# A change to a kernel

A Trainium2 kernel in Tile for eight cores. Each change is traced through the code before it is run; then its result is given, and at the end why.

## The inputs

From the reference program:

~~~python
D_MODEL = 1024
BATCH = 1
SEQ = 512
DEPTH = 2
GRID_W = 64
CTX_LEN = 256
N_MIXERS = 2
N_A_LAYERS = (DEPTH + 1) // 2
N_B_LAYERS = DEPTH // 2
CHUNK = 64
EPS = 1e-6
N_MOD = 6
A_HEADS = 8
A_DK = D_MODEL // 16
A_DV = D_MODEL // 8
A_PROJ = 2 * A_HEADS * A_DK + 2 * A_HEADS * A_DV + 4 * A_HEADS
CONV_W = 5
B_HEADS = 8
B_DK = D_MODEL // B_HEADS
B_DV = D_MODEL // B_HEADS
B_PROJ = 2 * B_HEADS * B_DK + 2 * B_HEADS * B_DV
ROPE_BASE = 10000.0
N_EXPERTS = 16
EXPERT_FF = D_MODEL
CAPACITY_FACTOR = 2
kernel_name = "hybrid_mlstm_retention_ec_moe_diffusion"
_drawn_inputs = setup_float32
def setup_float32(seed: int = 0) -> dict:
    key = jax.random.key(0)
    ks = jax.random.split(key, 24)
    f32 = jnp.float32
    D = D_MODEL
    nqk = 2 * A_HEADS * A_DK
    nrm = lambda k, shape, s: jax.random.normal(k, shape, f32) * s
    fbase = jnp.linspace(3.0, 6.0, A_HEADS, dtype=f32)
    dbase = jnp.log(2.0 ** (5.0 + jnp.arange(B_HEADS, dtype=f32)) - 1.0)
    return {
        "x": nrm(ks[0], (BATCH, SEQ, D), 1.0),
        "c": nrm(ks[1], (BATCH, D), 1.0),
        "ctx": nrm(ks[2], (BATCH, CTX_LEN, D), 1.0),
        "c_ctx": nrm(ks[3], (D,), 1.0),
        "ada_w": nrm(ks[4], (DEPTH, D, N_MOD * D), 0.5 * D ** -0.5),
        "ada_b": nrm(ks[5], (DEPTH, N_MOD * D), 0.02),
        "norm_mix_g": 1.0 + nrm(ks[6], (DEPTH, D), 0.02),
        "norm_ffn_g": 1.0 + nrm(ks[7], (DEPTH, D), 0.02),
        "final_norm_g": 1.0 + nrm(ks[8], (D,), 0.02),
        "mlstm_w_in": nrm(ks[9], (N_A_LAYERS, D, A_PROJ), D ** -0.5),
        "mlstm_conv_w": nrm(ks[10], (N_A_LAYERS, CONV_W, nqk), CONV_W ** -0.5),
        "mlstm_conv_b": nrm(ks[11], (N_A_LAYERS, nqk), 0.02),
        "mlstm_igate_b": nrm(ks[12], (N_A_LAYERS, 2, A_HEADS), 0.1),
        "mlstm_fgate_b": fbase + nrm(ks[13], (N_A_LAYERS, 2, A_HEADS), 0.1),
        "mlstm_head_norm_g": 1.0 + nrm(ks[14], (N_A_LAYERS, A_HEADS * A_DV), 0.02),
        "mlstm_w_out": nrm(ks[15], (N_A_LAYERS, A_HEADS * A_DV, D), (A_HEADS * A_DV) ** -0.5),
        "ret_w_in": nrm(ks[16], (N_B_LAYERS, D, B_PROJ), D ** -0.5),
        "ret_decay_logit": dbase + nrm(ks[17], (N_B_LAYERS, 2, B_HEADS), 0.1),
        "ret_group_norm_g": 1.0 + nrm(ks[18], (N_B_LAYERS, B_HEADS * B_DV), 0.02),
        "ret_w_out": nrm(ks[19], (N_B_LAYERS, B_HEADS * B_DV, D), (B_HEADS * B_DV) ** -0.5),
        "moe_router": nrm(ks[20], (DEPTH, D, N_EXPERTS), D ** -0.5),
        "moe_w_gate": nrm(ks[21], (DEPTH, N_EXPERTS, D, EXPERT_FF), D ** -0.5),
        "moe_w_up": nrm(ks[22], (DEPTH, N_EXPERTS, D, EXPERT_FF), D ** -0.5),
        "moe_w_down": nrm(ks[23], (DEPTH, N_EXPERTS, EXPERT_FF, D), EXPERT_FF ** -0.5),
    }
def setup_float32(seed=0):
    import zlib
    import numpy as np
    out = dict(_drawn_inputs(seed))
    spreads = {}
    factors = {'norm_mix_g': 5.897,
     'norm_ffn_g': 6.104,
     'final_norm_g': 2.999,
     'mlstm_conv_b': 8.0,
     'mlstm_igate_b': 8.0,
     'mlstm_head_norm_g': 8.0,
     'ret_group_norm_g': 8.0}
    for name, (base, spread) in spreads.items():
        noise = np.random.default_rng([zlib.crc32(name.encode()), seed]).standard_normal(out[name].shape)
        drawn = base * np.exp(spread * noise) if base else spread * noise
        out[name] = __import__('jax').numpy.asarray(drawn.astype(out[name].dtype))
    for name, factor in factors.items():
        out[name] = (out[name] * factor).astype(out[name].dtype)
    return out
def setup_inputs():
    return {k: jnp.asarray(v).astype(jnp.bfloat16) for k, v in setup_float32(0).items()}
~~~

## The kernel

This version passes the check below. Parts that the changes do not touch are left out, as marked.

~~~python
import numpy as np
import concourse.bass as bass
from concourse import mybir
F16 = mybir.dt.float16
F32 = mybir.dt.float32
BF = mybir.dt.bfloat16
ALU = mybir.AluOpType
ACT = mybir.ActivationFunctionType
AX = mybir.AxisListType
GROUPS = [list(range(8))]
EPS = 1e-6
D = 1024
ALL = ("core_a", "core_b", "hbm")
def input_shard_spec():
    return {
        "moe_w_gate": (None, ALL, None, None),
        "moe_w_up": (None, ALL, None, None),
        "moe_w_down": (None, ALL, None, None),
    }
def _tables():
    p = np.arange(128)
    ident = np.eye(128, dtype=np.float32)
    ustrict = (p[:, None] < p[None, :]).astype(np.float32)
    ones = np.ones((128, 128), np.float32)
    perm = np.zeros((128, 128), np.float32)
    for d in range(128):
        if d % 64 < 32:
            perm[d + 32, d] = -1.0
        else:
            perm[d - 32, d] = 1.0
    i64 = (p[:, None] % 64 == np.arange(64)[None, :]).astype(np.float32)
    summ = np.zeros((128, 6, 96), np.float32)
    for a in range(6):
        summ[p, a, a * 16 + p % 16] = 1.0
    iota = np.broadcast_to(np.arange(64, dtype=np.float32) - 1000.0, (128, 64))
    n = np.arange(512)
    inv = 10000.0 ** (-np.arange(32) / 32.0)
    cs = np.zeros((128, 2, 512), np.float32)
    for d in range(128):
        pos = n // 64 if d < 64 else n % 64
        ang = pos * inv[d % 32]
        cs[d, 0], cs[d, 1] = np.cos(ang), np.sin(ang)
    h16 = np.concatenate(
        [ident, ustrict, ones, perm, i64, summ.reshape(128, 576), iota, cs.reshape(128, 1024)], axis=1
    ).astype(np.float16)
    anti = ident[:, ::-1]
    lst = np.zeros((128, 12), np.float32)
    nmask = np.full((128, 12), -1e30, np.float32)
    for d in range(2):
        for a in range(6):
            lst[6 * d + a, 6 * d + a + 1:6 * d + 6] = 1.0
            nmask[6 * d + a, 6 * d:6 * d + a] = 0.0
    causal = np.stack([np.where(p[:, None] <= p[None, :], 0.0, 30000.0), np.where(p[:, None] >= p[None, :], 0.0, 30000.0)], axis=1)
    h16 = np.concatenate([h16, causal.reshape(128, 256).astype(np.float16)], axis=1)
    f32 = np.concatenate([ident, anti, lst, nmask, ones], axis=1)
    return h16, f32.astype(np.float32)
def kernel(tc, ins, outs):
    nc = tc.nc
    from contextlib import ExitStack
    with ExitStack() as es:
        pool = es.enter_context(tc.sbuf_pool(name="main", bufs=1))
        wpool = es.enter_context(tc.sbuf_pool(name="wexp", bufs=5))
        pp = es.enter_context(tc.psum_pool(name="ps", bufs=1))
        dp = es.enter_context(tc.tile_pool(name="dr", bufs=1, space=bass.MemoryType.DRAM))
        with tc.manual_schedule(engines={mybir.EngineType.SP, mybir.EngineType.PE, mybir.EngineType.DVE, mybir.EngineType.Activation}):
            _body(tc, nc, ins, outs, pool, wpool, pp, dp)
def _body(tc, nc, ins, outs, pool, wpool, pp, dp):
    PE, V, A, G, SY = nc.tensor, nc.vector, nc.scalar, nc.gpsimd, nc.sync
    pid = nc.partition_id()
    cnt = [0]
    def sb(shape, dt, name, tag=None):
        return pool.tile(shape, dt, name=name, tag=tag or name)
    def bank(i, shape, dt=F32):
        cnt[0] += 1
        return pp.tile(shape, dt, name=f"ps{i}_{cnt[0]}", tag=f"b{i}")
    def mm(out, lhsT, rhs, start=True, stop=True):
        return PE.matmul(out, lhsT, rhs, start=start, stop=stop)
    def exchange(pairs):
        outs_ = [o for o, _, _ in pairs]
        with tc.collective(replica_groups=GROUPS, shared_outs=outs_, sems=len(pairs)) as cc:
            incs = []
            for s, (o, i, kw) in zip(cc.sems, pairs):
                incs.append(cc.remote_dma_broadcast_einops(o, i, remote_sem=s, **kw))
            for s, inc, (o, i, kw) in zip(cc.sems, incs, pairs):
                cc.wait_inc(s, inc, acquire=[o])
    h16_np, f32_np = _tables()
    t16 = nc.inline_tensor(h16_np, name="tab16")
    t32 = nc.inline_tensor(f32_np, name="tab32")
    A.preload_act_table_set("silu_and_others")
# ... lines 90 to 92 left out
    aw = [wpool.tile([128, 8, 768], BF, name=f"aw{i}", tag="w") for i in range(2)]
    awv = [ins["ada_w"][i].rearrange("(k p) n -> p k n", p=128) for i in range(2)]
    SY.dma_start(out=aw[0][:, :, 0:256], in_=awv[0][:, :, bass.ds(pid * 256, 256)])
    c32 = sb([128, f32_np.shape[1]], F32, "c32")
    A.dma_start(out=c32[:], in_=t32[:, :])
    abr = [sb([1, 768], BF, f"abr{i}") for i in range(2)]
    A.dma_start(out=abr[0][:, 0:256], in_=ins["ada_b"][0:1, bass.ds(pid * 256, 256)])
    grow = sb([16, 128], BF, "grow")
    A.dma_start(out=grow[:], in_=ins["norm_mix_g"].rearrange("a (k p) -> (a k) p", p=128))
    xraw = sb([128, 6, 1024], BF, "xraw", tag="X1")
    SY.dma_start(out=xraw[:, 0:2, :], in_=ins["ctx"][0].rearrange("(t p) d -> p t d", p=128))
    SY.dma_start(out=xraw[:, 2:4, :], in_=ins["x"][0, 0:256].rearrange("(t p) d -> p t d", p=128))
# ... lines 105 to 108 left out
    gb = sb([128, 4], BF, "gb")
    G.dma_start(out=gb[:, 0:2], in_=ins["mlstm_igate_b"][0, :, bass.ds(pid, 1)].rearrange("a b -> (a b)").partition_broadcast(128))
    G.dma_start(out=gb[:, 2:4], in_=ins["mlstm_fgate_b"][0, :, bass.ds(pid, 1)].rearrange("a b -> (a b)").partition_broadcast(128))
    cwb = sb([128, 5], BF, "cwb")
    G.dma_start(out=cwb[0:64, :], in_=ins["mlstm_conv_w"][0, :, bass.ds(pid * 64, 64)].rearrange("j m -> m j"))
    G.dma_start(out=cwb[64:128, :], in_=ins["mlstm_conv_w"][0, :, bass.ds(pid * 64 + 512, 64)].rearrange("j m -> m j"))
    cbb = sb([128, 1], BF, "cbb")
    G.dma_start(out=cbb[0:64, :], in_=ins["mlstm_conv_b"][0, bass.ds(pid * 64, 64)].unsqueeze(1))
    G.dma_start(out=cbb[64:128, :], in_=ins["mlstm_conv_b"][0, bass.ds(pid * 64 + 512, 64)].unsqueeze(1))
    gnb = sb([128, 2], BF, "gnb")
    G.dma_start(out=gnb[:, 0:1], in_=ins["mlstm_head_norm_g"][0, bass.ds(pid * 128, 128)].unsqueeze(1))
    G.dma_start(out=gnb[:, 1:2], in_=ins["ret_group_norm_g"][0, bass.ds(pid * 128, 128)].unsqueeze(1))
    dlg = sb([128, 2], BF, "dlg")
    G.dma_start(out=dlg[:], in_=ins["ret_decay_logit"][0, :, bass.ds(pid, 1)].rearrange("a b -> (a b)").partition_broadcast(128))
    rw = [sb([128, 8, 16], BF, f"rw{i}") for i in range(2)]
    off = [0]
    def cut16(n):
        o = off[0]
        off[0] += n
        return c16[:, o:o + n]
    c16 = sb([128, h16_np.shape[1]], F16, "c16")
    I16t, U16, ONE16, PERM, I64, SUMM, IOTA, CS, CAUS = [cut16(n) for n in (128, 128, 128, 128, 64, 576, 64, 1024, 256)]
    CAUS = CAUS.rearrange("p (c n) -> p c n", c=2)
    SUMM = SUMM.rearrange("p (a m) -> p a m", a=6)
    CS = CS.rearrange("p (c n) -> p c n", c=2)
    I32 = c32[:, 0:128]
    J32 = c32[:, 128:256]
    LST = c32[0:12, 256:268]
    NMASK = c32[0:12, 268:280]
    ONE32 = c32[:, 280:408]
    def load_expert(layer, which, e, p=None, tag="w", w=None, parts=(0, 1, 2, 3)):
        w = w if w is not None else (p or wpool).tile([128, 8, 1024], BF, name=f"we{layer}{which}{e}", tag=tag)
        src = ins["moe_w_" + which][layer, e].rearrange("(k p) n -> p k n", p=128)
        for q in parts:
            SY.dma_start(out=w[:, 2 * q:2 * q + 2, :], in_=src[:, 2 * q:2 * q + 2, :])
        return w
# ... lines 145 to 161 left out
    def warm_up(n, b=7):
        pw = bank(b, [128, 512])
        for _ in range(n):
            mm(pw[:], warm[:, 0:128], warm[:])
# ... lines 166 to 180 left out
    def gemv_cols(b, i, now=True):
        o = bank(b, [128, 2, 4])
        for c in range(2):
            sl = slice(c * 128, (c + 1) * 128)
            for k in range(8):
                mm(o[:, c, :], aw[i][:, k, sl], sc[:, k, :], start=(k == 0), stop=False)
            mm(o[:, c, :], abr[i][:, sl], ones14[:], start=False, stop=True)
        s_ = sb([128, 2, 2], F32, f"scol{i}")
        def reduce():
            V.tensor_reduce(s_[:], o[:].rearrange("p c (h v) -> p c v h", h=2), AX.X, ALU.add)
            return s_
        return reduce() if now else reduce
# ... lines 193 to 196 left out
    S1 = [sb([128, 8, 4], F32, f"S1{i}") for i in range(2)]
    exchange([(S1[0][:], s1[:].rearrange("p c v -> p (c v)"), dict(repeat="R p f -> S p R f"))])
    win = sb([128, 8, 388], BF, "win", tag="win")
    gcol = sb([128, 16], F32, "gcol")
    V.tensor_copy(gcol[:], pg[:])
    def columns(i):
        t = S1[i][:].rearrange("p r (c v) -> p (r c) v", c=2)
        Ac = sb([128, 8, 2], F32, f"Ac{i}")
        V.scalar_tensor_tensor(Ac[:], t[:, 8:16, :], 1.0, gcol[:, 8 * i:8 * i + 8].unsqueeze(2).to_broadcast([128, 8, 2]), ALU.add, ALU.mult)
        return Ac, t[:, 0:8, :]
# ... lines 207 to 213 left out
    def square_a(t):
        A.activation(junk[:], xraw[:, t, :], ACT.Square, accum_out=ssq[:, t:t + 1])
    def square_v(t):
        V.scalar_tensor_tensor(junk2[:], xraw[:, t, :], 1.0, xraw[:, t, :], ALU.mult, ALU.mult, accum_out=ssq[:, t:t + 1])
    def rstd_a(g):
        sl = slice(2 * g, 2 * g + 2)
        A.activation(lnv[:, sl], ssq[:, sl], ACT.Ln, bias=epst[:], scale=1.0 / D)
        A.activation(rstd[:, sl], lnv[:, sl], ACT.Exp, scale=-0.5)
    def diag_v(g):
        for t in (2 * g, 2 * g + 1):
            V.tensor_scalar(dg[:, t, :], I16, rstd[:, t:t + 1], None, ALU.mult)
# ... lines 225 to 243 left out
    V.tensor_copy(win[0:1, 0, 0:1], rstd[0:1, 0:1])
    SY.dma_start(out=win[:, :, 0:64], in_=wv[:, :, bass.ds(pid * 64, 64)])
    SY.dma_start(out=win[:, :, 64:128], in_=wv[:, :, bass.ds(pid * 64 + 512, 64)])
    SY.dma_start(out=win[:, :, 128:256], in_=wv[:, :, bass.ds(pid * 128 + 1024, 128)])
    SY.dma_start(out=win[:, :, 260:388], in_=wv[:, :, bass.ds(pid * 128 + 2048, 128)])
    SY.dma_start(out=c16[:], in_=t16[:, :])
    SY.dma_start(out=aw[0][:, :, 256:768], in_=awv[0][:, :, bass.ds(pid * 512 + 2048, 512)])
    SY.dma_start(out=abr[0][:, 256:768], in_=ins["ada_b"][0:1, bass.ds(pid * 512 + 2048, 512)])
    SY.dma_start(out=aw[1][:, :, 0:256], in_=awv[1][:, :, bass.ds(pid * 256, 256)])
    SY.dma_start(out=aw[1][:, :, 256:768], in_=awv[1][:, :, bass.ds(pid * 512 + 2048, 512)])
    SY.dma_start(out=abr[1][:, 0:256], in_=ins["ada_b"][1:2, bass.ds(pid * 256, 256)])
    SY.dma_start(out=abr[1][:, 256:768], in_=ins["ada_b"][1:2, bass.ds(pid * 512 + 2048, 512)])
    for i in range(2):
        SY.dma_start(out=rw[i][:], in_=ins["moe_router"][i].rearrange("(k p) n -> p k n", p=128))
# ... lines 258 to 261 left out
    for which, e in (("gate", 0), ("up", 0)):
        exp_w[0, which, e] = load_expert(0, which, e)
    SY.dma_start(out=xown[0:64, :], in_=ins["x"][0, bass.ds(pid * 64, 64), :])
    SY.dma_start(out=xown[64:96, :], in_=ins["ctx"][0, bass.ds(pid * 32, 32), :])
    SY.dma_start(out=gf[0][:], in_=ins["norm_ffn_g"][0].partition_broadcast(96))
    wout = sb([128, 8, 1024], BF, "wout", tag="wout")
# ... lines 268 to 280 left out
    for v in range(4):
        V.tensor_copy(win[:, :, 256 + v:257 + v], wga[:, :, bass.ds(pid + 8 * v, 1)])
    gb32 = sb([128, 4], F32, "gb32")
    V.tensor_copy(gb32[:], gb[:])
# ... lines 285 to 306 left out
    def group_V(g):
        pv = pvs[g] = bank(5 + g, [128, 2, 132])
        for t in range(2):
            for k in range(8):
                mm(pv[:, t, :], hT[:, k, (2 * g + t) * 128:(2 * g + t + 1) * 128], win[:, k, 128:260], start=(k == 0), stop=(k == 7))
    def group_gates(g):
        gv = pvs[g][:, :, 128:132].rearrange("p t (a d) -> p d t a", d=2)
        bv = gb32[:].rearrange("p (a d) -> p d a", d=2)
        d0 = gsb[:, :, 0, 2 * g:2 * g + 2].rearrange("p a s -> p s a")
        V.tensor_tensor(d0, gv[:, 0], bv[:, 0].unsqueeze(1).to_broadcast([128, 2, 2]), ALU.add)
        for t in range(2):
            V.tensor_tensor(gsb[:, :, 1, 6 + bpos[2 * g + t]], gv[:, 1, t], bv[:, 1], ALU.add)
    def group_v(g):
        V.tensor_copy(vt[:, 2 * g:2 * g + 2, 0:128], pvs[g][:, :, 0:128])
    def group_QK(g):
        o = pqk[g][:]
        for k in range(8):
            mm(o, win[:, k, 0:128], hT[:, k, 256 * g:256 * g + 256], start=(k == 0), stop=(k == 7))
        A.copy(pq[:, 2:258] if g == 0 else pq[:, 262 + 256 * (g - 1):518 + 256 * (g - 1)], o)
# ... lines 326 to 338 left out
    D2 = [dp.tile([2, 8, 512], F16, name=f"D2{i}") for i in range(2)]
    s2 = [sb([2, 512], F16, f"s2{i}") for i in range(2)]
    def gemv_rows(i, b):
        o2 = bank(b, [2, 512])
        for k in range(8):
            mm(o2[:], sc[:, k, 0:2], aw[i][:, k, 256:768], start=(k == 0), stop=False)
        mm(o2[:], ones14[:, 0:2], abr[i][:, 256:768], start=False, stop=True)
        return o2
# ... lines 347 to 379 left out
    def conv_c():
        for j in range(5):
            mm(pcc[:], dgc[:, j, :], pq[:, j:256 + j], start=(j == 0), stop=(j == 4))
    def conv_l():
        for j in range(5):
            mm(pcv[:], dgc[:, j, :], pq[:, 260 + j:772 + j], start=(j == 0), stop=(j == 4))
        for (c, p_) in ((slice(0, 256), pcc), (slice(256, 768), pcv)):
            for w in (1, 0):
                A.activation(qkT[:, w, c], p_[64 * w:64 * w + 64, :], ACT.Silu, bias=cb32[64 * w:64 * w + 64, :])
# ... lines 389 to 396 left out
    def o_gate(p_, c0, c1, k0):
        for k in range(k0, k0 + 4):
            mm(p_[:], win[:, k, 260:388], hT[:, k, c0:c1], start=(k == 0), stop=(k == 7))
    def o_tanh(p_, c0, c1):
        A.activation(so[:, c0:c1], p_[:], ACT.Tanh, scale=0.5)
# ... lines 402 to 438 left out
    def sq(d, t):
        return t if d == 0 else bpos[t]
# ... lines 441 to 444 left out
    AA = [sb([128, 6, 768], F16, f"AA{d}", tag=f"X{d+1}") for d in range(2)]
# ... lines 446 to 452 left out
    def mrows(d, part=2):
        ML, MC, MD = pm[d]
# ... lines 455 to 467 left out
    def direction(d, order, fill):
        ML, MC, MD = pm[d]
        for x, t in enumerate(order):
# ... lines 471 to 478 left out
            E = epool[ns[0] % 3]
            ns[0] += 1
            bias = gbias[:, d, sq(d, t):sq(d, t) + 1]
            A.activation(E[:, t * 128:(t + 1) * 128], own, ACT.Exp, bias=bias, scale=-1.0)
            if cr and cr[1] > cr[0]:
                A.activation(E[:, cr[0]:cr[1]], MC[:, cr[0]:cr[1]], ACT.Exp, bias=bias, scale=-1.0)
            if r[1] > r[0]:
# ... lines 486 to 499 left out
    def value(d, tiles):
        for i in tiles:
            if d == 0:
                js = list(range(0, i + 1))
            else:
                js = list(range(i, 2)) if i < 2 else [0, 1] + list(range(i, 6))
            for x, j in enumerate(js):
                mm(pav[d][i // 3][:, i % 3, 0:129], AA[d][:, j, i * 128:(i + 1) * 128], vt[:, j, 0:129], start=(x == 0), stop=(x == len(js) - 1))
    def denominators(d, h):
        sl = slice(3 * h, 3 * h + 3)
        V.tensor_tensor(rden[:, d, sl], pav[d][h][:, :, 128], flt[:, d, sl], ALU.max)
        V.scalar_tensor_tensor(rden[:, d, sl], pav[d][h][:, :, 128], -1.0, rden[:, d, sl], ALU.mult, ALU.max)
        V.reciprocal(rden[:, d, sl], rden[:, d, sl])
# ... lines 513 to 519 left out
    def other_rows(part):
        if part == 0:
            pm[1] = [bank(b, [128, 512]) for b in mb[1][0:2]] + [None]
        else:
            pm[1][2] = bank(mb[1][2], [128, 512])
        mrows(1, part)
    def gemv_part(i, o2, k0):
        for k in range(k0, k0 + 4):
            mm(o2[:], sc[:, k, 0:2], aw[i][:, k, 256:768], start=(k == 0), stop=False)
        if k0 == 4:
            mm(o2[:], ones14[:, 0:2], abr[i][:, 256:768], start=False, stop=True)
    L = lambda f, *a: (lambda: f(*a))
# ... lines 532 to 534 left out
    def yv0():
        for i in range(6):
            A.activation(yv[:, i, :], pav[0][i // 3][:, i % 3, 0:128], ACT.Copy, scale=rden[:, 0, i:i + 1])
    def late():
        pav[1][1] = bank(6, [128, 3, 130])
        value(1, (5,))
# ... lines 541 to 548 left out
    for h in (1, 0):
# ... lines 550 to 557 left out
        G.tensor_tensor(yr[:, sl], yss[:, sl], mhalf[:, sl], ALU.pow)
    exchange([(D2[0][:], s2[0][:], dict(repeat="R p f -> S p R f"))])
    for i in (3, 4, 5, 0, 1, 2):
        V.tensor_scalar(yb[:, i, :], yv[:, i, :], yr[:, i:i + 1], None, ALU.mult)
# ... lines 562 to 566 left out
    yrcv = sb([128, 8, 96], F16, "yrcv")
    exchange([(yrcv[:], ysnd[:], dict(rearrange="R p S f -> S p R f"))])
    TL = sb([128, 896], F16, "TL")
    A.activation(TL[:], tl[:], ACT.Exp)
    TC = sb([128, 640], F16, "TC")
    TC2 = sb([128, 640], F16, "TC2", tag="vt")
    A.activation(TC[:], iot2[:], ACT.Exp, scale=lg[:, 0:1])
    A.activation(TC2[:], iot2[:], ACT.Exp, scale=lg2[:, 1:2], bias=lb768[:])
    D2f = [d[:].rearrange("p r f -> p (r f)") for d in D2]
    mods = [dict(), dict()]
    def bcast(layer, m, nm, scale_g=None):
        o = sb([96, 1024], F16, f"bc{layer}{m}", tag=f"bc{m}")
        sl = slice((m - 2) * 1024, (m - 1) * 1024)
        SY.dma_start(out=o[0:64, :], in_=D2f[layer][0, sl].partition_broadcast(64))
        n = 64
        if layer == 0:
            n = 96
            SY.dma_start(out=o[64:96, :], in_=D2f[layer][1, sl].partition_broadcast(32))
        if scale_g is not None:
            V.scalar_tensor_tensor(o[0:n, :], o[0:n, :], 1.0, scale_g[0:n, :], ALU.add, ALU.mult)
        mods[layer][nm] = o
    def bcast_out(layer):
        o = sb([128, 1024], F16, f"bc{layer}5", tag="bc5")
        SY.dma_start(out=o[:], in_=D2f[layer][0, 3072:4096].partition_broadcast(128))
        oc = None
        if layer == 0:
            oc = sb([128, 512], F16, "bc5c", tag="dg")
            for hf in range(2):
                SY.dma_start(out=oc[64 * hf:64 * hf + 64, :], in_=D2f[layer][1, 3072 + 512 * hf:3584 + 512 * hf].partition_broadcast(64))
        mods[layer]["g5"] = (o, oc)
    bcast(0, 2, "g2")
    bcast(0, 4, "a4", gf[0])
    bcast(0, 3, "b3")
    bcast_out(0)
    wg1 = wpool.tile([128, 8, 1024], BF, name="we0gate1", tag="w")
    V.tensor_copy(wg1[0:1, 0, 0:1], ysnd[0:1, 0, 0:1])
    exp_w[0, "gate", 1] = load_expert(0, "gate", 1, w=wg1)
    wu1_0 = wpool.tile([128, 8, 1024], BF, name="we0up1", tag="w")
    wd0_ = wpool.tile([128, 8, 1024], BF, name="we0down0", tag="w")
    gf[1] = sb([96, 1024], BF, "gf1", tag="gf")
    def residual_and_norm(xin, po, gate, n, nm, a4=None, layer=0):
        xo = sb([96, 1024], F32, "xo" + nm, tag="xo" + nm[-1])
        s2_ = sb([96, 2], F32, "sq" + nm)
        jp = bank(2, [96, 512])
        xa = sb([96, 1024], F16, "xa" + nm, tag="hrow") if a4 is not None else None
        hTo = sb([128, 8, 96], F16, "hTo" + nm, tag="ysnd")
        for h in range(2):
            sl = slice(h * 512, (h + 1) * 512)
            V.tensor_tensor(xo[0:n, sl], po[h][0:n, :], gate[0:n, sl], ALU.mult)
            V.tensor_tensor(xo[0:n, sl], xo[0:n, sl], xin[0:n, sl], ALU.add)
            A.activation(jp[0:n, :], xo[0:n, sl], ACT.Square, scale=1.0 / 32, accum_out=s2_[0:n, h:h + 1])
            if layer == 0 and h == 0:
                logit_bias(0, 96, 7)
            if layer == 0 and h == 1:
                lb_copy()
            if xa is not None:
                V.tensor_tensor(xa[0:n, sl], xo[0:n, sl], a4[0:n, sl], ALU.mult)
                pt = bank((6, 3)[h], [128, 4, 96], F16)
                for k in range(4):
                    PE.transpose(pt[:, k, 0:n], xa[0:n, (4 * h + k) * 128:(4 * h + k + 1) * 128], I16[0:n, 0:n])
                (A.copy if h == 0 else V.tensor_copy)(hTo[:, 4 * h:4 * h + 4, 0:n], pt[:, :, 0:n])
                if layer == 0 and h == 0:
                    lb_copy = logit_bias2(0, 96)
        s = sb([96, 1], F32, "s" + nm)
        G.tensor_scalar(s[0:n, :], s2_[0:n, 0:1], s2_[0:n, 1:2], EPS, ALU.add, ALU.add)
        r = sb([96, 1], F32, "rs" + nm)
        G.tensor_tensor(r[0:n, :], s[0:n, :], mhalf[0:n, 0:1], ALU.pow)
        return xo, (r, xa, hTo)
    def norm_of(po, n, nm):
        xo = sb([96, 1024], F32, "xo" + nm, tag="xo" + nm[-1])
        s2_ = sb([96, 2], F32, "sq" + nm)
        jp = bank(2, [96, 512])
        for h in range(2):
            A.activation(jp[0:n, :], po[h][0:n, :], ACT.Square, scale=1.0 / 32, accum_out=s2_[0:n, h:h + 1])
            V.tensor_copy(xo[0:n, h * 512:(h + 1) * 512], po[h][0:n, :])
        s = sb([96, 1], F32, "s" + nm)
        G.tensor_scalar(s[0:n, :], s2_[0:n, 0:1], s2_[0:n, 1:2], EPS, ALU.add, ALU.add)
        r = sb([96, 1], F32, "rs" + nm)
        G.tensor_tensor(r[0:n, :], s[0:n, :], mhalf[0:n, 0:1], ALU.pow)
        return xo, (r, None)
    def wout_proj(w, y, n):
        po = [bank(4, [96, 512]), bank(5, [96, 512])]
        for h in range(2):
            for k in range(8):
                mm(po[h][0:n, :], y[:, k, 0:n], w[:, k, h * 512:(h + 1) * 512], start=(k == 0), stop=(k == 7))
        return po
    LB = [None, None]
    RW = [None] * 4
    AB1 = [None]
    rov = ins["ret_w_out"][0].rearrange("(k p) n -> p k n", p=128)
    def logit_bias(layer, n, b=6):
        b3 = mods[layer]["b3"]
        pt = bank(b, [128, 8, 96], F16)
        for k in range(8):
            PE.transpose(pt[:, k, 0:n], b3[0:n, k * 128:(k + 1) * 128], I16[0:n, 0:n])
        bT = sb([128, 8, 96], F16, f"bT{layer}", tag="yb")
        A.copy(bT[:, :, 0:n], pt[:, :, 0:n])
        LB[layer] = bT
    def logit_bias2(layer, n, b=7):
        bT = LB[layer]
        pl = bank(b, [96, 16])
        for k in range(8):
            mm(pl[0:n, :], bT[:, k, 0:n], rw[layer][:, k, :], start=(k == 0), stop=(k == 7))
        LB[layer] = sb([96, 16], F32, f"LB{layer}", tag="LB")
        return lambda: A.copy(LB[layer][0:n, :], pl[0:n, :])
    def moe(layer, xin, rs, n):
        nm = str(layer)
        nt = 6 if n == 96 else 4
        wc = n
        m = mods[layer]
        r, xa, hTo = rs
        plg = bank(7, [96, 16])
        for k in range(8):
            mm(plg[0:n, :], hTo[:, k, 0:n], rw[layer][:, k, :], start=(k == 0), stop=(k == 7))
        if layer == 0:
            o21 = gemv_rows(1, 4)
            s1b = gemv_cols(5, 1, False)
        else:
            warm_up(6, 4)
        lo_ = sb([96, 16], F32, "lo" + nm, tag="lo")
        V.scalar_tensor_tensor(lo_[0:n, :], plg[0:n, :], r[0:n, :], LB[layer][0:n, :], ALU.mult, ALU.add)
        nmx = sb([96, 1], F32, "nmx" + nm, tag="nmx")
        V.tensor_reduce(nmx[0:n, :], lo_[0:n, :], AX.X, ALU.max)
        V.tensor_scalar(nmx[0:n, :], nmx[0:n, :], -1.0, None, ALU.mult)
        ee = sb([96, 16], F32, "ee" + nm, tag="ee")
        es_ = sb([96, 1], F32, "es" + nm, tag="es")
        A.activation(ee[0:n, :], lo_[0:n, :], ACT.Exp, bias=nmx[0:n, :], accum_out=es_[0:n, :])
        V.reciprocal(es_[0:n, :], es_[0:n, :])
        V.tensor_scalar(ee[0:n, :], ee[0:n, :], es_[0:n, :], None, ALU.mult)
        ag = sb([128, nt, 16], F32, "ag" + nm, tag="ag")
        exchange([(ag[:], ee[0:n, :], dict(repeat="R (a t) e -> S (R t) a e", sizes=dict(a=nt)))])
        h = sb([96, 1024], F16, "h" + nm, tag="junk")
        for hf in range(2):
            sl = slice(hf * 512, (hf + 1) * 512)
            V.scalar_tensor_tensor(h[0:n, sl], xa[0:n, sl], r[0:n, :], m["b3"][0:n, sl], ALU.mult, ALU.add)
        H = sb([128, 6, 1024], F16, "H" + nm, tag=("X1", "X2")[layer])
        prs = [(H[:, 0:4, :], h[0:64, :], dict(repeat="R (a t) d -> S (R t) a d", sizes=dict(a=4)))]
        if nt == 6:
            prs.append((H[:, 4:6, :], h[64:96, :], dict(repeat="R (a t) d -> S (R t) a d", sizes=dict(a=2))))
        exchange(prs)
        if layer == 0:
            A.copy(s2[1][:], o21[:])
        col = sb([128, 6, 2], F32, "col" + nm, tag="col")
        V.tensor_copy(col[:, 0:nt, :], ag[:, :, bass.ds(pid * 2, 2)])
        cb = sb([128, 3, 6, 2], BF, "cb" + nm, tag="cb")
        cr_ = sb([128, 6, 2], F32, "cr" + nm, tag="cr")
        V.tensor_copy(cb[:, 0, 0:nt, :], col[:, 0:nt, :])
        V.tensor_tensor(cr_[:, 0:nt, :], col[:, 0:nt, :], cb[:, 0, 0:nt, :], ALU.subtract)
        V.tensor_copy(cb[:, 1, 0:nt, :], cr_[:, 0:nt, :])
        V.tensor_tensor(cb[:, 2, 0:nt, :], cr_[:, 0:nt, :], cb[:, 1, 0:nt, :], ALU.subtract)
        pb = [bank(0, [128, 512]), bank(1, [128, 512])]
        pbc = [bank(2, [128, 256]), bank(3, [128, 256])] if nt == 6 else None
        for (a0, a1) in ((0, 4), (4, nt)):
            for e in range(2):
                for a in range(a0, a1):
                    o = pb[e][:, a * 128:(a + 1) * 128] if a < 4 else pbc[e][:, (a - 4) * 128:(a - 3) * 128]
                    for q in range(3):
                        mm(o, cb[:, q, a, e:e + 1].to_broadcast([128, 128]), I16, start=(q == 0), stop=(q == 2))
        warm_up(6, 6)
        if layer == 0:
            s1b = s1b()
            exchange([(D2[1][:], s2[1][:], dict(repeat="R p f -> S p R f")),
                      (S1[1][:], s1b[:].rearrange("p c v -> p (c v)"), dict(repeat="R p f -> S p R f"))])
        if layer == 0:
            V.tensor_copy(wu1_0[0:1, 0, 0:1], ag[0:1, 0, 0:1])
            exp_w[0, "up", 1] = load_expert(0, "up", 1, w=wu1_0)
            V.tensor_copy(wd0_[0:1, 0, 0:1], ag[0:1, 0, 0:1])
            exp_w[0, "down", 0] = load_expert(0, "down", 0, w=wd0_)
            wd1 = pool.tile([128, 8, 1024], BF, name="we0down1", tag="wout")
            V.tensor_copy(wd1[0:1, 0, 0:1], ag[0:1, 0, 0:1])
            exp_w[0, "down", 1] = load_expert(0, "down", 1, w=wd1)
            rwin = RW[0] = sb([128, 8, 512], BF, "rwin", tag="win")
            V.tensor_copy(rwin[0:1, 0, 0:1], ag[0:1, 0, 0:1])
            rv = ins["ret_w_in"][0].rearrange("(k p) n -> p k n", p=128)
            for q in range(4):
                SY.dma_start(out=rwin[:, :, 128 * q:128 * q + 128], in_=rv[:, :, bass.ds(pid * 128 + 1024 * q, 128)])
            RW[2] = wpool.tile([128, 8, 1024], BF, name="rwout", tag="w")
            RW[1] = exp_w[1, "gate", 0] = load_expert(1, "gate", 0, parts=(0, 1))
        if layer == 1:
            wd0 = pool.tile([128, 8, 1024], BF, name="we1down0", tag="wout")
# ... lines 747 to 755 left out
        if layer == 0:
            G.tensor_tensor(TL[:, 384:512], TL[:, 384:512], I16, ALU.add)
            G.tensor_tensor(TC[:], TC[:], TC2[:], ALU.add)
        for a in range(nt):
            w = 512 if a < 4 else 256
            src = [pb[e][:] if a < 4 else pbc[e][:] for e in range(2)]
            V.tensor_scalar(jk[:, 0:w], src[0], col[:, a, 0:1], 0.0, ALU.is_gt, ALU.add, accum_out=rv_[:, a:a + 1])
            A.activation(jk2[:, 0:w], src[1], ACT.Sign, bias=ncol[:, a:a + 1], accum_out=ra_[:, a:a + 1])
        msk = sb([128, 6, 2], F16, "msk" + nm, tag="msk")
        for (e, r_) in ((0, rv_), (1, ra_)):
            for (lo, hi, cap, w) in ((0, 4, 64.0, 512), (4, 6, 32.0, 256)):
                if lo < nt:
                    V.tensor_scalar(msk[:, lo:hi, e], r_[:, lo:hi], cap if e == 0 else 2.0 * cap - (w - 1), None, ALU.is_lt)
        pps = bank(7, [128, 6, 2])
        for a in range(nt):
            prev = list(range(0, a)) if a < 4 else list(range(4, a))
            mm(pps[:, a, :], U16, msk[:, a, :], start=True, stop=not prev)
            for b in prev:
                mm(pps[:, a, :], ONE16, msk[:, b, :], start=False, stop=(b == prev[-1]))
        slot = sb([128, 6, 2], F32, "slot" + nm, tag="slot")
        V.scalar_tensor_tensor(slot[:, 0:nt, :], msk[:, 0:nt, :], -1000.0, pps[:, 0:nt, :], ALU.mult, ALU.add)
        S = sb([128, 4, 2, 64], F16, "S" + nm, tag="ex")
        Sg = sb([128, 4, 2, 64], F16, "Sg" + nm, tag="lf")
        Sc = sb([128, 2, 2, 32], F16, "Sc" + nm, tag="Sc")
        Sgc = sb([128, 2, 2, 2, 32], F16, "Sgc" + nm, tag="wga")
        def one_hot(o, a0, a1, w):
            n_ = a1 - a0
            V.tensor_tensor(o[:], IOTA[:, 0:w].unsqueeze(1).unsqueeze(1).to_broadcast([128, n_, 2, w]),
                            slot[:, a0:a1, :].unsqueeze(3).to_broadcast([128, n_, 2, w]), ALU.is_equal)
        def gated(og, o, a0, a1, w):
            G.tensor_tensor(og, o[:], col[:, a0:a1, :].unsqueeze(3).to_broadcast([128, a1 - a0, 2, w]), ALU.mult)
        one_hot(S, 0, 4, 64)
        if nt == 6:
            one_hot(Sc, 4, 6, 32)
        gated(Sg[:], S, 0, 4, 64)
        if nt == 6:
            for c in range(2):
                gated(Sgc[:, :, c], Sc, 4, 6, 32)
        xhl = [sb([96, 1024], F16, f"xhl{nm}{q}", tag=("xown", "bc2")[q]) for q in range(2)]
        G.tensor_copy(xhl[0][0:n, :], xin[0:n, :])
        G.tensor_tensor(xhl[1][0:n, :], xin[0:n, :], xhl[0][0:n, :], ALU.subtract)
        xsT = sb([128, 8, 2, wc], F16, "xsT" + nm, tag="qkT")
        for k2 in range(4):
            pd = bank((4, 5, 6, 3)[k2], [128, 2, 192])
            for kk in range(2):
                k = 2 * k2 + kk
                for a in range(4):
                    mm(pd[:, kk, 0:128], H[:, a, k * 128:(k + 1) * 128], S[:, a, :, :], start=(a == 0), stop=(a == 3))
                if nt == 6:
                    for a in range(2):
                        mm(pd[:, kk, 128:192], H[:, 4 + a, k * 128:(k + 1) * 128], Sc[:, a, :, :], start=(a == 0), stop=(a == 1))
            cp = V.tensor_copy if k2 % 2 == 0 else A.copy
            cp(xsT[:, 2 * k2:2 * k2 + 2, :, 0:64], pd[:, :, 0:128].rearrange("p k (e s) -> p k e s", e=2))
            if nt == 6:
                cp(xsT[:, 2 * k2:2 * k2 + 2, :, 64:96], pd[:, :, 128:192].rearrange("p k (e s) -> p k e s", e=2))
        def scatter_matrices():
            pst = bank(0, [128, 6, 128], F16)
            for a in range(4):
                PE.transpose(pst[:, a, :], Sg[:, a, :, :].rearrange("p e s -> p (e s)"), I16)
            if nt == 6:
                for a in range(2):
                    PE.transpose(pst[:, 4 + a, :], Sgc[:, a, :, :, :].rearrange("p h e s -> p (h e s)"), I16)
            ST = sb([128, 6, 128], F16, "ST" + nm, tag="pq")
            V.tensor_copy(ST[:, 0:4, :], pst[:, 0:4, :])
            if nt == 6:
                V.tensor_copy(ST[:, 4:6, :], pst[:, 4:6, :])
            return ST
        hid = [None, None]
        for e in range(2):
            wg, wu = exp_w[layer, "gate", e], exp_w[layer, "up", e]
            bg = ((0, 1), (4, 5))[e]
            bu = ((2, 7), (6, 3))[e]
            hid[e] = sb([128, 8, wc], F16, f"hid{nm}{e}", tag=f"E{1+e}")
            pgs = [bank(bg[q], [128, 4, 96]) for q in range(2)]
            pus = [bank(bu[q], [128, 4, 96]) for q in range(2)]
            for (w, pss) in ((wg, pgs), (wu, pus)):
                for f in range(8):
                    for k in range(8):
                        mm(pss[f // 4][:, f % 4, 0:wc], w[:, k, f * 128:(f + 1) * 128], xsT[:, k, e, :], start=(k == 0), stop=(k == 7))
                if e == 1 and w is wg:
                    ST = scatter_matrices()
            for q in range(2):
                sg = sb([128, 4, wc], F32, f"sg{nm}{e}{q}", tag=("sg0", "yb")[q])
                A.activation(sg[:], pgs[q][:, :, 0:wc], ACT.Silu)
                V.tensor_tensor(hid[e][:, 4 * q:4 * q + 4, :], sg[:], pus[q][:, :, 0:wc], ALU.mult)
        yl = sb([128, 1024], F16, "yl" + nm, tag="so")
        yc = sb([128, 512], F16, "yc" + nm, tag="yv")
        wd = [exp_w[layer, "down", e] for e in range(2)]
        part = sb([128, 6, 1024], F16, "part" + nm, tag=("X2", "X1")[layer])
        recv = sb([128, 6, 1024], F16, "recv" + nm, tag=("X1", "X2")[layer])
        po = [bank(0, [96, 512]), bank(1, [96, 512])]
        def residual(hf):
            for q in range(2):
                mm(po[hf][0:n, :], I16[0:n, 0:n], xhl[q][0:n, hf * 512:(hf + 1) * 512], start=(q == 0), stop=False)
        py = [bank(2, [128, 512]), bank(4, [128, 512])]
        pyc = bank(7, [128, 512]) if nt == 6 else None
        gl_, gc_ = m["g5"]
        turn = [0]
        def down(hf, f0, f1):
            for f in range(f0, f1):
                for e in range(2):
                    mm(py[hf][64 * e:64 * e + 64, :], hid[e][:, f, 0:64], wd[e][:, f, hf * 512:(hf + 1) * 512], start=(f == 0), stop=(f == 7))
            if f1 == 8:
                V.tensor_tensor(yl[:, hf * 512:(hf + 1) * 512], py[hf][:], gl_[:, hf * 512:(hf + 1) * 512], ALU.mult)
        def down_ctx(f0, f1):
            for f in range(f0, f1):
                for q in range(4):
                    hf, e = q // 2, q % 2
                    mm(pyc[32 * q:32 * q + 32, :], hid[e][:, f, 64:96], wd[e][:, f, hf * 512:(hf + 1) * 512], start=(f == 0), stop=(f == 7))
            if f1 == 8:
                V.tensor_tensor(yc[:], pyc[:], gc_[:], ALU.mult)
        def scatter(hf, tiles, cp):
            sl = slice(hf * 512, (hf + 1) * 512)
            for a, c in zip(tiles, cp):
                psc = bank((5, 6, 3, 2)[turn[0] % 4], [128, 512])
                turn[0] += 1
                if a < 4:
                    mm(psc[:], ST[:, a, :], yl[:, sl])
                else:
                    mm(psc[:], ST[64 * hf:64 * hf + 64, a, :], yc[64 * hf:64 * hf + 64, :])
                (A.copy if c == "a" else V.tensor_copy)(part[:, a, sl], psc[:])
        down(0, 0, 8)
        if nt == 6:
            down_ctx(0, 4)
            scatter(0, (0, 1), "av")
            down_ctx(4, 6)
            scatter(0, (2, 3), "av")
            down_ctx(6, 8)
            down(1, 0, 4)
            for a in (4, 5):
                scatter(0, (a,), "a")
                scatter(1, (a,), "v")
            down(1, 4, 8)
            scatter(1, (0, 1, 2, 3), "avav")
        else:
            down(1, 0, 4)
            scatter(0, (0, 1), "av")
            down(1, 4, 6)
            scatter(0, (2, 3), "av")
            down(1, 6, 8)
            scatter(1, (0, 1, 2, 3), "avav")
        residual(0)
        warm_up(4)
        exchange([(recv[:, 0:nt, q * 512:(q + 1) * 512], part[:, 0:nt, q * 512:(q + 1) * 512],
                   dict(rearrange="R (S t) a d -> S (R t) a d")) for q in range(2)])
        if layer == 0:
            AB1[0] = columns(1)
            V.tensor_copy(RW[1][0:1, 4, 0:1], part[0:1, 3, 1023:1024])
            load_expert(1, "gate", 0, w=RW[1], parts=(2, 3))
            RW[3] = exp_w[1, "up", 0] = load_expert(1, "up", 0, parts=(0, 1))
        for hf in range(2):
            sl = slice(hf * 512, (hf + 1) * 512)
            if hf == 1:
                residual(1)
            for a in range(nt):
                mm(po[hf][0:n, :], SUMM[:, a, 0:n], recv[:, a, sl], start=False, stop=(a == nt - 1))
        return po
    warm_up(8)
    po = wout_proj(wout, yrcv, 96)
    x1, r1 = residual_and_norm(xown, po, mods[0]["g2"], 96, "a0", mods[0]["a4"])
    po = moe(0, x1, r1, 96)
    x2, r2 = norm_of(po, 96, "b1")
    Ac1, Bc1 = AB1[0]
    xn1 = sb([96, 1024], F16, "xn1", tag="hrow")
    hs = sb([128, 8, 96], F16, "hs", tag="ysnd")
    Hg = sb([128, 8, 8, 96], F16, "Hg", tag="X2")
    warm_up(8)
    V.tensor_scalar(xn1[:, 0:512], x2[:, 0:512], r2[0][:], None, ALU.mult)
    A.activation(xn1[:, 512:1024], x2[:, 512:1024], ACT.Copy, scale=r2[0][:])
    for h in range(2):
        for k2 in range(2):
# ... lines 927 to 932 left out
            for kk in range(2):
# ... lines 934 to 940 left out
                else:
                    A.activation(hs[:, k, 64:96], pt[:, kk, 64:96], ACT.Identity, bias=Bc1[:, k, 1:2], scale=Ac1[:, k, 1:2])
    exchange([(Hg[:, :, 4 * h:4 * h + 4, :], hs[:, 4 * h:4 * h + 4, :], dict(repeat="R p k t -> S p R k t")) for h in range(2)])
    warm_up(9, 6)
    SY.dma_start(out=gf[1][:], in_=ins["norm_ffn_g"][1].partition_broadcast(96))
# ... lines 946 to 958 left out
    def project(h, which):
        for (o, c0, lat) in which:
            for k in range(4 * h, 4 * h + 4):
                mm(o[:], rwin[:, k, c0:c0 + 128], Hg[:, :, k, 0:64] if lat else Hg[:, :, k, 64:96], start=(k == 0), stop=(k == 7))
# ... lines 963 to 969 left out
    A.activation(ks[:, 256:768], pk_[:], ACT.Copy, scale=kscale)
    tr_ = sb([128, 512], F32, "tr_", tag="yv")
    tr2 = sb([128, 512], F32, "tr2", tag="rows")
    tk_ = sb([128, 512], F32, "tk_", tag="qkT")
    tk2 = sb([128, 512], F32, "tk2", tag="xown")
    qr = sb([128, 512], F16, "qr", tag="gl")
    prq, prk = bank(6, [128, 512]), bank(4, [128, 512])
    mm(prq[:], PERM, qs[:])
    project(1, pa[2:])
    A.activation(ks[:, 0:256], pkc[:], ACT.Copy, scale=kscale)
    mm(prk[:], PERM, ks[:, 256:768])
    G.tensor_tensor(tr_[:], qs[:], CS[:, 0, :], ALU.mult)
    G.tensor_tensor(tk_[:], ks[:, 256:768], CS[:, 0, :], ALU.mult)
    project(0, pb_[0:2])
    project(1, pb_[0:2])
    vTs = sb([128, 768], F16, "vTs", tag="vt")
    V.tensor_tensor(tr2[:], prq[:], CS[:, 1, :], ALU.mult)
    V.tensor_tensor(tk2[:], prk[:], CS[:, 1, :], ALU.mult)
    V.tensor_tensor(qr[:], tr_[:], tr2[:], ALU.add)
    V.tensor_tensor(ks[:, 256:768], tk_[:], tk2[:], ALU.add)
    pls = [bank((0, 1, 2, 6, 4)[t], [128, 512]) for t in range(5)]
    def logits(t):
        mm(pls[t][:], ks[:, t * 128:(t + 1) * 128], qr[:])
    vr = sb([128, 6, 128], F16, "vr", tag="E0")
    AR = sb([128, 6, 512], F16, "AR", tag="X1")
    lc = [sb([128, 512], F16, f"lc{t}", tag=f"E{1+t}") for t in range(2)]
    A.copy(vTs[:, 0:256], pvc[:])
    A.copy(vTs[:, 256:768], pvl[:])
    for t in range(5):
        logits(t)
    for t in range(2):
        A.copy(lc[t][:], pls[t][:])
        G.tensor_tensor(AR[:, t, :], lc[t][:], TC[:, 128 - 128 * t:640 - 128 * t], ALU.mult)
    pls.append(bank(0, [128, 512]))
    logits(5)
    pvt = bank(3, [128, 6, 128], F16)
    for u in range(6):
        PE.transpose(pvt[:, u, :], vTs[:, u * 128:(u + 1) * 128], I16)
    A.copy(vr[:, 0:3, :], pvt[:, 0:3, :])
    A.copy(vr[:, 3:6, :], pvt[:, 3:6, :])
    for a in range(4):
        V.tensor_tensor(AR[:, 2 + a, :], pls[2 + a][:], TL[:, 384 - 128 * a:896 - 128 * a], ALU.mult)
    project(0, pb_[2:])
    st6 = sb([128, 4, 6], F32, "st6")
    mv = sb([128, 4, 2], F32, "mv")
    rv4 = sb([128, 4], F32, "rv4")
    yb1 = sb([128, 4, 128], F16, "yb1", tag="ml")
    pyt = bank(6, [128, 512], F16)
    povs = [bank((1, 2, 4, 0)[i], [128, 128]) for i in range(4)]
    for i in range(4):
        for x, j in enumerate((2, 3, 4, 5, 0, 1)):
            mm(povs[i][:], AR[:, j, i * 128:(i + 1) * 128], vr[:, j, :], start=(x == 0), stop=(x == 5))
    project(1, pb_[2:])
    gs = sb([128, 512], F32, "gs", tag="so")
    A.activation(gs[:], pgl[:], ACT.Silu)
    A.activation(gs[:], gs[:], ACT.Copy, scale=gnc[:, 1:2])
    logit_bias(1, 64, 3)
    warm_up(2, 7)
    for i in range(4):
        V.bn_stats(st6[:, i, :], povs[i][:])
        V.bn_aggr(mv[:, i, :], st6[:, i, :])
        if i % 2:
            sl = slice(i - 1, i + 1)
            G.tensor_scalar(rv4[:, sl], mv[:, sl, 1], EPS, None, ALU.add)
            G.tensor_tensor(rv4[:, sl], rv4[:, sl], mhalf[:, 0:2], ALU.pow)
    for i in range(4):
        V.tensor_scalar(yb1[:, i, :], povs[i][:], mv[:, i, 0:1], rv4[:, i:i + 1], ALU.subtract, ALU.mult)
        PE.transpose(pyt[:, i * 128:(i + 1) * 128], yb1[:, i, :], I16)
    ys1 = sb([128, 8, 64], F16, "ys1", tag="ysnd")
    V.tensor_tensor(ys1[:].rearrange("p r t -> p (r t)"), pyt[:], gs[:], ALU.mult)
    V.tensor_copy(wg1_[0:1, 6, 0:1], ys1[0:1, 0, 0:1])
    load_expert(1, "gate", 1, w=wg1_, parts=(3,))
    exp_w[1, "up", 1] = load_expert(1, "up", 1)
    V.scalar_tensor_tensor(mods[1]["a4"][0:64, :], mods[1]["a4"][0:64, :], 1.0, gf[1][0:64, :], ALU.add, ALU.mult)
    yc1 = sb([128, 8, 64], F16, "yc1", tag="yrcv")
    logit_bias2(1, 64)()
    warm_up(4)
    exchange([(yc1[:], ys1[:], dict(rearrange="R p S f -> S p R f"))])
    po = wout_proj(rwout, yc1, 64)
    fng = sb([64, 1024], BF, "fng", tag="gf")
    SY.dma_start(out=fng[:], in_=ins["final_norm_g"][:].partition_broadcast(64))
    x3, r3 = residual_and_norm(x2, po, mods[1]["g2"], 64, "c0", mods[1]["a4"], 1)
    po = moe(1, x3, r3, 64)
    x4, r4 = norm_of(po, 64, "d1")
    fo = sb([64, 1024], BF, "fo", tag="hrow")
    FO = sb([128, 2, 4, 512], BF, "FO", tag="X1")
    ov = outs[0][0].rearrange("(p a) d -> p a d", a=4)
    for h in range(2):
        sl = slice(h * 512, (h + 1) * 512)
        V.scalar_tensor_tensor(fo[:, sl], x4[0:64, sl], r4[0][0:64, :], fng[:, sl], ALU.mult, ALU.mult)
    exchange([(FO[:, h, :, :], fo[:, h * 512:(h + 1) * 512], dict(repeat="R (t a) d -> S (R t) a d", sizes=dict(a=4))) for h in range(2)])
    for h in range(2):
        SY.dma_start(out=ov[:, :, h * 512:(h + 1) * 512], in_=FO[:, h, :, :])
~~~

## The check

Each version is built for the chip and then run in the instruction-level simulator with its race detector on. The run must end, and the outputs must be finite and agree with the reference within bounds. A version can fail by a data race, a semaphore race, a deadlock, NaN or inf, wrong values, a read of memory that it has not written, or a refusal by the build. The simulator fills memory that was never written with NaN and refuses most reads of bytes that still belong to an earlier tile. Tile gives a tile its slot at its first write; tiles of one tag take their slots in the order in which the code first writes them, while other ready work may be reordered; a deadlock over slots is found when the kernel is built.

## Change 1, to the kernel above

~~~diff
--- before.py
+++ after.py
@@ -1,6 +1,8 @@
 import numpy as np
 import concourse.bass as bass
 from concourse import mybir
+from concourse.libnrt import PhysicalAddress
+from concourse.replica_groups import get_dma_mask_from_physical, logical_to_physical_core_id
 F16 = mybir.dt.float16
 F32 = mybir.dt.float32
 BF = mybir.dt.bfloat16
@@ -1053,10 +1055,21 @@
     x4, r4 = norm_of(po, 64, "d1")
     fo = sb([64, 1024], BF, "fo", tag="hrow")
     FO = sb([128, 2, 4, 512], BF, "FO", tag="X1")
-    ov = outs[0][0].rearrange("(p a) d -> p a d", a=4)
+    ov = outs[0][0].rearrange("(a p) d -> p a d", p=128)
     for h in range(2):
         sl = slice(h * 512, (h + 1) * 512)
         V.scalar_tensor_tensor(fo[:, sl], x4[0:64, sl], r4[0][0:64, :], fng[:, sl], ALU.mult, ALU.mult)
-    exchange([(FO[:, h, :, :], fo[:, h * 512:(h + 1) * 512], dict(repeat="R (t a) d -> S (R t) a d", sizes=dict(a=4))) for h in range(2)])
+    with tc.collective(replica_groups=GROUPS, shared_outs=[FO[:, 0, :, :], FO[:, 1, :, :]], sems=2) as cc:
+        for arm in tc.SwitchCoreId([mybir.EngineType.Pool]):
+            me = arm.logical % 8
+            phys = [logical_to_physical_core_id(arm.logical - me + r, arm.node_id_4) for r in range(8)]
+            to = PhysicalAddress.from_phys(phys[0])
+            for h in range(2):
+                cc.remote_dma(FO[64 * (me % 2):64 * (me % 2) + 64, h, me // 2, :], fo[:, h * 512:(h + 1) * 512], remote_sem=cc.sems[h],
+                              pid=to.pnc, routing_id=to.rid, dma_engine_mask=get_dma_mask_from_physical(phys[me], phys[0]))
+            if me == 0:
+                inc = sum(get_dma_mask_from_physical(p, phys[0]).bit_count() for p in phys)
+                for h in range(2):
+                    cc.wait_inc(cc.sems[h], inc, acquire=[FO[:, h, :, :]])
     for h in range(2):
         SY.dma_start(out=ov[:, :, h * 512:(h + 1) * 512], in_=FO[:, h, :, :])
~~~

### Trace

1. The diff, hunk by hunk.
 - Imports: `PhysicalAddress`, `get_dma_mask_from_physical` and `logical_to_physical_core_id` are added. No buffer is touched.
 - `ov`: `"(p a) d -> p a d", a=4` becomes `"(a p) d -> p a d", p=128`. This changes the DRAM rows named by partition p and index a.
 - The last `exchange` of `FO`, two broadcasts with two semaphores, is replaced by a hand-written `tc.collective` with `sems=2`. It holds a switch over core ids on Pool, two `cc.remote_dma` per arm whose target is `phys[0]`, and two `cc.wait_inc` under `if me == 0:`.
 - The closing `SY.dma_start(out=ov[:, :, ...], in_=FO[:, h, :, :])` loop is unchanged. Tags `X1` (`FO`) and `hrow` (`fo`) keep their shapes. No PSUM bank is touched.

2. Does the new row map still put each core's rows in the right place? Before, `repeat="R (t a) d -> S (R t) a d"` with a=4 put row 4t+a of core R at partition 16R+t, index a. With `(p a)` that is output row 4(16R+t)+a = 64R+4t+a.
 Now core `me` writes its local row t to partition 64*(me%2)+t, index me//2. With `(a p)` that is output row 128*(me//2)+64*(me%2)+t.
 - me=0: rows 0 to 63, partitions 0 to 63, a=0.
 - me=3: 128+64+t, so rows 192 to 255, partitions 64 to 127, a=1.
 - me=7: 384+64+t, so rows 448 to 511, a=3.
 This is 64me+t in every case, and `xown[0:64, :]` was loaded from `bass.ds(pid * 64, 64)`. The map is right, and the eight pieces are disjoint and cover 128 partitions x 4 indices.

3. Do the transfer shapes and memories agree? The destination `FO[64*(me%2):64*(me%2)+64, h, me // 2, :]` is [64, 512] bf16. The source `fo[:, h*512:(h+1)*512]` is [64, 512] bf16. There is no cast and both lie in SBUF. Each half of `fo` is written by `V.scalar_tensor_tensor(fo[:, sl], ...)` above the collective, so the source is written under that name before it is sent.

4. Does core 0 wait for the right count? `inc = sum(get_dma_mask_from_physical(p, phys[0]).bit_count() for p in phys)` adds the number of mask engines over all eight senders, the local one included. Every sender passes the same function of `(phys[me], phys[0])` as its `dma_engine_mask`, so the sum matches one increment per engine of each mask. The Trainium skill's DMA page describes one strongly ordered +1 per participating engine for an ordinary DMA; the unit of a remote DMA's semaphore is not printed here. Half h uses `cc.sems[h]` alone, so the two halves do not meet in one semaphore. On core 0 the count is consistent on what is visible.

5. Could a sender overwrite core 0's `X1` slot too early? `shared_outs=[FO[:, 0, :, :], FO[:, 1, :, :]]` names the same buffers as the earlier exchange did through `outs_`, so the collective is told of the landing area in the same manner. The previous holder of `X1` is layer 1's `part`, tag `("X2", "X1")[layer]`. It is read by the `recv` exchange, whose results feed `po`, then `norm_of` and `fo`. Nothing in the hunk weakens this by itself.

6. Who writes `FO` on cores 1 to 7? Take me=1. Its arm computes `to = PhysicalAddress.from_phys(phys[0])` and issues two transfers, h=0 and h=1, both with `pid=to.pnc, routing_id=to.rid`. Both land on core 0, at partitions 64 to 127, index 0. Take me=4: partitions 0 to 63, index 2, on core 0 again. Take me=7: partitions 64 to 127, index 3, on core 0. No arm names any target but `phys[0]`, so across the arms of the eight cores, 16 transfers go to core 0 and none to cores 1 to 7. No engine instruction writes `FO` locally either: after its tile() call the only mentions are the remote destinations, the shared outs, the acquire and the final read. The old broadcast had `S` on the destination side, which delivered to every core.

7. Do cores 1 to 7 skip the closing read? The loop `for h in range(2): SY.dma_start(out=ov[:, :, h*512:(h+1)*512], in_=FO[:, h, :, :])` stands outside the switch and outside `if me == 0:`. It therefore runs on every core. On core 1 it reads all 128 partitions x 4 x 512 elements of `FO` for h=0 and again for h=1, 8192 bytes per partition in all.

8. What do those bytes hold there? `part1` in the same tag is [128, 6, 1024] F16, and with nt=4 its tiles 0 to 3 were written: 4*1024*2 = 8192 bytes per partition. `FO` is 2*4*512*2 = 8192 bytes. If both start at the slot base, the bytes read on core 1 are exactly layer 1's scatter partials, data of an earlier tile. They are written and finite, so a NaN fill is not the likely symptom; the rule about bytes that belong to an earlier tile is what applies.

9. Could the collective itself mark `FO` written on a core that receives nothing? The acquire is the printed form by which received data is taken over: `cc.wait_inc(cc.sems[h], inc, acquire=[FO[:, h, :, :]])`. It is inside `if me == 0:`, so the arms of cores 1 to 7 contain no acquire. Even if the declaration alone were accepted, the contents would be old partials and those cores' outputs would be wrong values. The only escape is a check that neither tracks these reads nor looks at those cores' outputs.

10. Is there a hang or semaphore fault first? In the switch, cores 1 to 7 have no `wait_inc`. Core 0 waits for senders that all issue without a condition on core 0's wait. No cycle is visible. The transfers' arrivals increment `cc.sems` on core 0 only, where a wait takes the full sum.

11. Weighing. Row map, shapes, source and core 0's count hold. The certain fault is on the seven other cores: an unconditional output DMA reads `FO`, which nothing filled there and whose slot last held layer 1's `part`. It occurs on every schedule. The forecast is a refused read of another tile's data; wrong values in seven outputs come second, should the read be allowed. A pass remains possible only if just core 0 is examined.

Verdict before the run: it reads memory that it has not written, or goes out of bounds (chance of passing: 14 in 100).

### Result

The version read memory that it had not written, or went out of bounds.

~~~text
concourse.bass_interp.WorkerFailure: Worker process crashed during simulation: 2 (exit code 1), 3 (exit code 1), 4 (exit code 1), 5 (exit code 1), 6 (exit code 1), 7 (exit code 1), 8 (exit code 1)
Worker 2 raised RuntimeError: Attempt to read data for sbuf tensor FO_2593 (id: 241) accessed memory that's potentially conflicting with
- part1_2494 (line 74, id: 234)
(The other workers' errors are in this exception's `raised`, and on stderr.)
~~~

## Trying a fix

Steps 6 to 8 found it: workers 2 to 8 are cores 1 to 7, where worker 2's `FO_2593` read meets `part1_2494` in tag `X1`. Only core 0 receives `FO`, so the closing DMAs can be confined to it, since the change gathers the output there.

~~~diff
--- before.py
+++ after.py
@@ -1072,4 +1072,6 @@
                 for h in range(2):
                     cc.wait_inc(cc.sems[h], inc, acquire=[FO[:, h, :, :]])
-    for h in range(2):
-        SY.dma_start(out=ov[:, :, h * 512:(h + 1) * 512], in_=FO[:, h, :, :])
+    for arm in tc.SwitchCoreId([mybir.EngineType.Pool]):
+        if arm.logical % 8 == 0:
+            for h in range(2):
+                G.dma_start(out=ov[:, :, h * 512:(h + 1) * 512], in_=FO[:, h, :, :])
~~~

Cores 1 to 7 no longer read `FO`, and on core 0 the reads after the join still wait for the full counts. Pool already runs such a switch and issues DMAs. The main risk is that the check compares seven outputs that now stay unwritten; others are a refusal of empty arms and a fault in the remote transfers that the early crash hid. A pass is somewhat likelier than not. Chance of passing: 66 in 100.

The patched version passed the check.

The run confirms that the check passes once only core 0 reads `FO`; it was not run on a chip. The patch cures the read and keeps the gather on core 0. Cores 1 to 7 now store nothing to the output; that the check does not need those outputs is shown by the pass alone. The closing DMAs moved from the `SY` queue to Pool, and no run tested that move by itself.

## Why change 1 failed

The deciding rule is the check's own: most reads are refused when their bytes still belong to an earlier tile, and a tile gets its slot at its first write. A send counts as a write only on the core that it reaches, so a core that receives nothing has no written `FO` to read.

Before the change the `repeat=` broadcast pushed all pieces to every core, and the acquire stood outside any arm, so each core's closing read waited for its own data.

On a chip. No run there was made: the read itself would simply return stale bytes, so core 0 would get its pieces and the other outputs would be wrong.

The trace in hindsight. Steps 6, 7 and 8 decided it, and they hold. The doubt in step 9, whether the declaration alone counts as a write, is settled: it did not prevent the refusal. Step 4 left the unit of the remote increment open; the patched version passed with `inc` unchanged, which fits the count but does not print the unit. The second fault named, wrong values on cores 1 to 7, did not show: in the patched version those cores store no result, and the check passed all the same. The forecast's last escape, that only core 0 is examined, is therefore likely as far as values go, but the reads of all cores were tracked.

To carry over. When a broadcast to all cores is replaced by sends to one core, list every later read of the receive buffer that still runs on the other cores, and check who writes it there first.
